# A change to a kernel

A Trainium2 kernel in raw Bass. Each change is traced through the code before it is run; then its result is given, and at the end why.

## The inputs

From the reference program:

~~~python
D_MODEL = 1024
BATCH = 1
SEQ = 256
DEPTH = 2
CHUNK = 64
EPS = 1e-6
N_A = DEPTH // 2
N_B = DEPTH - N_A
A_CHUNK = 128
A_DFF = 2 * D_MODEL
A_GROUPS = 8
A_GROUP_DIM = A_DFF // A_GROUPS
B_HEADS = 16
B_HEAD_DIM = D_MODEL // B_HEADS
N_LEFT_CHUNKS = 8
BAND = (N_LEFT_CHUNKS + 1) * CHUNK
MAX_REL = 256
ATTN_SCALE = B_HEAD_DIM ** -0.5
NEG_INF = -1e30
FFN_HIDDEN = -(-8 * D_MODEL // (3 * 256)) * 256
DEPTH_2 = 1
MEM_LEN = 256
HEAD_DIM = 64
NSA_HEADS = 8
NSA_KV_HEADS = 2
NSA_GROUP = NSA_HEADS // NSA_KV_HEADS
SB_HEADS = 8
MIX_WIDTH = (NSA_HEADS + SB_HEADS) * HEAD_DIM
CMP_LEN = 32
CMP_STRIDE = 16
CMP_HIDDEN = 256
SEL_BLOCK = 64
SEL_TOPK = 16
WINDOW = 512
Q_BLOCK = 128
ROT_DIM = HEAD_DIM // 4
ROPE_THETA = 500000.0
MEM_HEADS = 4
D_FF = 2816
NORM_EPS = 1e-6
NEG = -1e30
FORCE_SCORE = 1e4
KV_W = NSA_KV_HEADS * HEAD_DIM
IN_COLS = sum(IN_SPLITS)
_drawn_inputs = setup_inputs
def setup_inputs(seed=0):
    out = dict(first_inputs(seed))
    for name, value in second_inputs(seed + 1).items():
        if name != "x":
            out[name + "_2"] = value
    return out
def setup_inputs(seed=0):
    import zlib
    import numpy as np
    out = dict(_drawn_inputs(seed))
    spreads = {}
    factors = {'a_sgu_norm': 5.47,
     'kv_norm': 8.0,
     'b_norm': 8.0,
     'b_rel_bias': 5.303,
     'ffn_norm': 2.988,
     'nsa_q_norm_2': 8.0,
     'nsa_kc_norm_2': 8.0,
     'nsa_ks_norm_2': 8.0,
     'nsa_kw_norm_2': 8.0,
     'cmp_pos_k_2': 8.0,
     'cmp_pos_v_2': 3.128,
     'mem_x_norm_2': 8.0,
     'mem_kv_norm_2': 8.0,
     'mem_q_norm_2': 8.0,
     'mem_k_norm_2': 8.0,
     'ffn2_norm_2': 3.257}
    for name, (base, spread) in spreads.items():
        noise = np.random.default_rng([zlib.crc32(name.encode()), seed]).standard_normal(out[name].shape)
        drawn = base * np.exp(spread * noise) if base else spread * noise
        out[name] = __import__('jax').numpy.asarray(drawn.astype(out[name].dtype))
    for name, factor in factors.items():
        out[name] = (out[name] * factor).astype(out[name].dtype)
    return out
~~~

## The kernel

This version passes the check below. Parts that the changes do not touch are left out, as marked.

~~~python
from contextlib import ExitStack
import numpy as np
import concourse.bass as bass
from concourse import mybir
P = 128
F32 = mybir.dt.float32
F32R = mybir.dt.float32r
I32 = mybir.dt.int32
ALU = mybir.AluOpType
ACT = mybir.ActivationFunctionType
AX_X = mybir.AxisListType.X
TOK = 256
# ... lines 13 to 15 left out
HEAD = 64
SCALE = HEAD ** -0.5
# ... lines 18 to 36 left out
BLK = 512
# ... lines 38 to 58 left out
def build(nc, ins, out):
# ... lines 60 to 64 left out
        for c0 in list(range(start, n_cols, BLK)) + list(range(0, start, BLK)):
# ... lines 66 to 71 left out
        for k0 in range(0, rows // P, 2):
# ... lines 73 to 91 left out
    for c0 in (D, D + BLK):
        for k0 in (0, 4):
            units.append((4, BLK, [(0, part(ins["w_kv"], k0 * P, 4, c0, BLK))]))
    U_KQ = len(units)
    for c0 in range(0, D, 256):
# ... lines 97 to 102 left out
    for c0, n in ((BLK, BLK), (0, BLK), (2 * BLK, Z_SQ - 2 * BLK)):
        for k0 in (0, 4):
# ... lines 105 to 107 left out
    for c0 in (Z_SQ, Z_SK):
        units.append((KD, 256, [(0, part(ins["w_in_2"], 0, KD, c0, 256))]))
    U_SV = len(units)
    for k0 in (0, 4):
        units.append((4, BLK, [(0, part(ins["w_in_2"], k0 * P, 4, Z_SV, BLK))]))
    U_SQK.append(len(units))
    for c0 in (Z_SQ + 256, Z_SK + 256):
# ... lines 115 to 118 left out
    for k0 in (4, 6):
# ... lines 120 to 167 left out
    def freed(n):
        if n in ACT_SHARES:
            return s_pfree, ACT_SHARES.index(n) + 1
        before = len([x for x in ACT_FREED if x < n])
        return (s_afree, before + 1) if n in ACT_FREED else (s_tfree, n + 1 - before - len([x for x in ACT_SHARES if x < n]))
# ... lines 173 to 211 left out
    F.append(ffn_numbers())
    T_MIX2 = tile_splits()
    C_MIN = blocks(4)
    N_CSEL = banks(1)
# ... lines 216 to 222 stand in the diff
    PARTS2 = [(0, 0), (1, 0), (0, 1), (1, 1)]
    N_S2, N_P2, N_R2 = [], [], {}
    N_S2.append(banks(2))
    N_S2.append(banks(2))
# ... lines 227 to 262 left out
    ACT_FREED += [n + g for n in N_S2 + N_MX + N_S3 + N_P3 for g in range(2)] + [N_CHT] + N_R3
    ACT_FREED += list(N_R1.values()) + list(N_R2.values())
    with ExitStack() as ctx:
        def sb(name, shape, dt=F32, where=ctx):
            return where.enter_context(nc.sbuf_tensor(name, shape, dt))
        def sem(name):
            return ctx.enter_context(nc.semaphore(name))
        acc = [ctx.enter_context(nc.psum_tensor(f"acc{i}", [P, BLK], F32)) for i in range(4)]
        tb = [ctx.enter_context(nc.psum_tensor(f"turn{i}", [P, BLK], F32)) for i in range(4)]
        def line_up(name, where=ctx):
# ... lines 273 to 279 left out
        xt = [sb("xt0", [P, 2, KD, TOK], F32R)]
        with ExitStack() as s:
            xt.append(sb("xt1", [P, 2, KD, TOK], F32R, where=s))
        with ExitStack() as s:
# ... lines 284 to 286 left out
            mqt = sb("mqt", [P, 4, TOK], where=s)
# ... lines 288 to 295 left out
        upto = sb("upto", [P, P])
        after = sb("after", [P, P])
# ... lines 298 to 316 left out
        with ExitStack() as s:
            ht = sb("ht", [P, 2, FFN_KT, TOK], F32R, where=s)
            sg = sb("sg", [P, 2, TT, FFN_BLK], where=s)
            hh = sb("hh", [P, 2, TT, FFN_BLK], where=s)
        with ExitStack() as s:
            rel = sb("rel", [P, B_HEADS, TOK], where=s)
            qt = sb("qt", [P, KD, TOK], where=s)
            kt_ = sb("kt", [P, KD, TOK], where=s)
# ... lines 325 to 331 left out
        with ExitStack() as s:
            z = sb("z", [P, TT, Z_HELD], where=s)
            line_up("under_stick", s)
            stick = sb("stick", [P, 4, 384], where=s)
            ident_r = sb("ident_r", [P, P], F32R, where=s)
            unseen_r = sb("unseen_r", [P, P], F32R, where=s)
            ahead_r = sb("ahead_r", [P, P], F32R, where=s)
            sqk = sb("sqk", [P, 2, 4, TOK], where=s)
            kkt = sb("kkt", [P, 2, TOK], where=s)
# ... lines 341 to 358 left out
            wgt = sb("wgt", [P, 3, TT, 8], where=s)
            cmx = sb("cmx", [P, 16], where=s)
            csum = sb("csum", [P, 3, 16], where=s)
            mx2 = sb("mx2", [P, 12, 4], where=s)
            nm2 = sb("nm2", [P, 12, 4], where=s)
# ... lines 364 to 371 stand in the diff
            sc3 = sb("sc3", [P, 2, 2, BLK], where=s)
            pt3 = sb("pt3", [P, 2, 2, BLK], where=s)
            mx3 = sb("mx3", [P, 4, 4], where=s)
            nm3 = sb("nm3", [P, 4, 4], where=s)
            sum3 = sb("sum3", [P, TT, 4], where=s)
# ... lines 377 to 381 left out
            squares_out = sb("squares_out", [P, D], where=s)
        nr = work[:, 0:1536].rearrange("p (t h d) -> p t h d", t=TT, d=HEAD)
        cmp_a = work[:, 1536:2048].rearrange("p (c g i) -> p c g i", c=2, g=2)
        cmp_g = work[:, 2048:3072].rearrange("p (c l n) -> p c l n", c=2, l=16)
# ... lines 386 to 391 stand in the diff
        s_loaded = [sem(f"loaded{i}") for i in range(RAW)]
        s_x = [sem(f"x_loaded{t}") for t in range(TT)]
        s_part = [sem(f"first_units_loaded{i}") for i in range(3)]
        s_phi = sem("first_units_high")
# ... lines 396 to 411 left out
        s_turned = sem("bank_filled")
        s_thi = sem("turned_high")
        s_tfree = sem("bank_read")
# ... lines 415 to 442 left out
        s_cused = sem("cmp_weights_used")
        s_cpart = sem("cmp_parts_read")
        s_fold = sem("fold_built")
        s_ckn = sem("cmp_key_normed")
# ... lines 447 to 453 stand in the diff
        s_tri = sem("stick_summed")
        s_sbpv = sem("stick_pv")
        s_sbhi = sem("stick_high")
        s_sbo = sem("stick_low")
# ... lines 458 to 480 left out
        def win_pieces(u):
            return [(slice(k * BLK, (k + 1) * BLK), gain_t[:, 4 * (u % 2) + k:4 * (u % 2) + k + 1]) for k in range(4)]
# ... lines 483 to 489 left out
        def spread(ap, dims):
            return bass.AP(ap.tensor, ap.offset, [list(ap.ap[0])] + dims)
# ... lines 492 to 495 left out
        def _(sp):
# ... lines 497 to 502 left out
            for p, (what, u) in enumerate(loads):
                if p < 2:
                    done = ((s_part[0], s_part[1]), (s_part[2], s_loaded[1]))[p]
                    for i in range(2):
                        sp.dma_start(raw[:, p, i * UNIT // 2:(i + 1) * UNIT // 2].rearrange("p (k n) -> p k n", k=2),
                                     part(ins["a_w_in"], (4 * p + 2 * i) * P, 2, A_DFF, BLK)).then_inc(done[i], 16)
# ... lines 509 to 511 left out
                if (what, u) == ("unit", U_F3):
                    sp.wait_ge(s_tri, 8)
                    sp.dma_start(mq_w, part(ins["mem_wq_2"], 0, KD, 0, 256)).then_inc(s_mqw, 16)
                if (what, u) == ("unit", U_F3 + RAW):
                    sp.wait_ge(s_turned, N_P2[5] + 2)
# ... lines 517 to 533 left out
            for half in range(2):
                cols = slice(half * BLK, (half + 1) * BLK)
                sp.wait_ge(s_read, F[3]["cd"] + 1 + half)
                sp.dma_start(out[0, P:TOK, cols], X[:, 1, cols]).then_inc(s_out, 16)
            sp.wait_ge(s_out, 16 * 3)
        @block.gpsimd
        def _(pool):
# ... lines 541 to 571 left out
            def rsqrt_of(dst, src, n, width, ready, value, done):
                pool.wait_ge(ready, value)
                link(nc.gpsimd.tensor_scalar(src, src, 1.0 / width, EPS, ALU.mult, ALU.add))
                nc.gpsimd.tensor_tensor(dst, src, halfpow[0:src.shape[0], 0:n], ALU.pow).then_inc(done, 1)
                finished[done] = finished.get(done, 0) + 1
                pool.wait_ge(done, finished[done])
# ... lines 578 to 629 left out
            for i, (t, g) in enumerate(OUT_AT):
                pool.wait_ge(s_rs, i + 1)
                nc.gpsimd.tensor_copy(xn[:, t, g * BLK:(g + 1) * BLK].rearrange("p (h d) -> p h d", d=HEAD),
                                      spread(rs1[:, t, 8 * g:8 * g + 8], [[1, 8], [0, HEAD]])).then_inc(s_wide, 1)
            row_rsqrts(2)
            load_gain(G_MEMKV)
            pool.wait_ge(*freed(F[1]["norm"][1][0] + 1))
# ... lines 637 to 660 left out
            def spread_weights(i):
                w, t = PARTS2[i]
                pool.wait_ge(s_wgt, i + 1)
                nc.gpsimd.tensor_copy(xn[:, t, w * BLK:(w + 1) * BLK].rearrange("p (j g d) -> p j g d", j=4, g=2),
                                      spread(wgt[:, w + 1, t, :], [[1, 4], [4, 2], [0, HEAD]])).then_inc(s_wide2, 1)
# ... lines 666 to 677 left out
        def _(act):
            done = [0]
# ... lines 680 to 701 left out
            def high(n, dst):
                act.wait_ge(s_turned, n + 1)
# ... lines 704 to 719 left out
            def ffn(f):
                u0, c0, tr = U_FFN[f][0], F[f]["c"], F[f]["tr"]
                for b in range(FFN_NB):
# ... lines 723 to 727 left out
                    for t in range(TT):
                        nc.scalar.activation(sg[:, b % 2, t, :], acc[2 * ((c0 + b) % 2) + t][:, 0:FFN_BLK],
                                             ACT.Silu, scale=rstd[:, R_FFN[f], t:t + 1]).then_inc(s_silu, 1)
# ... lines 731 to 770 left out
            for b in range(8):
                act.wait_ge(s_used, U_WIN + 2 * b + 2)
                for t in range(TT):
                    last = nc.scalar.activation(uv[:, t, (b + 4) % 8 * BLK:((b + 4) % 8 + 1) * BLK],
                                                acc[2 * ((C_WIN + b) % 2) + t][:], ACT.Gelu,
                                                scale=rstd[:, R_A, t:t + 1])
# ... lines 777 to 805 left out
            def read_sums(t, g):
                n = N_R1[t, g]
                act.wait_ge(s_turned, n + 1)
                nc.scalar.activation(xn[:, t, g * BLK:(g + 1) * BLK], tb[n % 4][:], ACT.Copy).then_inc(s_afree, 1)
# ... lines 810 to 877 left out
            def read_sqk(b, i):
                act.wait_ge(s_used, U_SQK[b] + i + 1)
                dst = (sqt, skt)[i][:, 2 * b:2 * b + 2, :].rearrange("p k n -> p (k n)")
                nc.scalar.activation(dst, acc[2 * i][:], ACT.Copy).then_inc(s_kq, 1)
            def stick_logs(b):
                if b:
                    act.wait_ge(s_sbpv, b)
                for h in range(4):
                    n = N_SB[b] + h
                    act.wait_ge(s_turned, n + 1)
# ... lines 888 to 896 stand in the diff
                nc.scalar.activation(pair(xt_hl(0), 0, 4 + 2 * b), acc[(3, 1)[b]][:], ACT.Copy).then_inc(s_sbhi, 1)
            def exps2(i):
                t, w, js = STEPS2[i]
                nk = keys_of(t)
                for g in range(2):
                    act.wait_ge(s_max, K_SW + 2 * i + g + 1)
                    for e, j in enumerate(js):
                        seg = slice(e * nk, (e + 1) * nk)
                        last = nc.scalar.activation(sc2[:, i % 2, g, seg], tb[(N_S2[i] + g) % 4][:, seg], ACT.Exp,
                                                    scale=SCALE, bias=nm2[:, 2 * i + g, e:e + 1],
                                                    accum_out=sum2[:, w, t, 4 * g + j:4 * g + j + 1])
                    last.then_inc(s_afree, 1)
            def turned_shares(i):
                for g in range(2):
                    n = N_P2[i] + g
                    act.wait_ge(s_turned, n + 1)
                    act.wait_ge(s_pv, K_SW + 2 * i - 1 + g)
                    nc.scalar.activation(pt2[:, g, :], tb[n % 4][:], ACT.Copy).then_inc(s_pfree, 1)
            def exps3(t):
                for half in range(2):
                    act.wait_ge(s_max, K_MATT + 2 * t + half + 1)
                    for j in range(2):
                        seg = slice(j * TOK, (j + 1) * TOK)
                        last = nc.scalar.activation(sc3[:, t, half, seg], tb[(N_S3[t] + half) % 4][:, seg], ACT.Exp,
                                                    scale=eff3[:, t, 2 * j + half:2 * j + half + 1],
                                                    bias=nm3[:, 2 * t + half, j:j + 1],
                                                    accum_out=sum3[:, t, 2 * j + half:2 * j + half + 1])
                    last.then_inc(s_afree, 1)
            def read_weights(w, t):
                n = N_R2[w, t]
                act.wait_ge(s_turned, n + 1)
                nc.scalar.activation(xn[:, t, w * BLK:(w + 1) * BLK], tb[n % 4][:], ACT.Copy).then_inc(s_afree, 1)
            def high_on(t):
                act.wait_ge(*((s_o, 5) if t else freed(N_CO)))
                nc.scalar.activation(xt_rows(0, 0, t, 0), on[:, t, :].rearrange("p (k n) -> p k n", k=4),
                                     ACT.Copy).then_inc(s_onhi, 1)
            def mem_rows(t):
                for q in range(2):
                    n = N_MX[t] + q
                    act.wait_ge(s_turned, n + 1)
                    nc.scalar.activation(sc3[:, t, q, :], tb[n % 4][:], ACT.Copy).then_inc(s_afree, 1)
            def shares3(t):
                for half in range(2):
                    n = N_P3[t] + half
                    act.wait_ge(s_turned, n + 1)
                    nc.scalar.activation(pt3[:, t, half, :], tb[n % 4][:], ACT.Copy).then_inc(s_afree, 1)
            def read_sums3(t):
                n = N_R3[t]
                act.wait_ge(s_turned, n + 1)
                nc.scalar.activation(mo3[:, t, :], tb[n % 4][:, 0:256], ACT.Copy).then_inc(s_afree, 1)
            split_to(U_MIN + 6)
            act.wait_ge(s_built, 3)
            nc.scalar.activation(ident_r[:], ident[:], ACT.Copy).then_inc(s_masks, 1)
            nc.scalar.activation(unseen_r[:], unseen[:], ACT.Copy).then_inc(s_masks, 1)
# ... lines 951 to 981 left out
            act.wait_ge(s_turned, N_CHT + 1)
# ... lines 983 to 989 left out
            last.then_inc(s_afree, 1)
# ... lines 991 to 1004 left out
            nc.scalar.activation(cmp_s, cmp_s, ACT.Exp, scale=SCALE).then_inc(s_cexp, 1)
# ... lines 1006 to 1036 left out
        def _(dve):
            done = [0]
# ... lines 1039 to 1057 left out
            def low(n, m, dst, hi):
# ... lines 1059 to 1062 left out
                V.tensor_tensor(dst, src, hi.bitcast(F32), ALU.subtract).then_inc(s_tfree, 1)
# ... lines 1064 to 1068 left out
            def scaled(src, r, g, t, dst=None, done=None):
# ... lines 1070 to 1072 left out
                V.scalar_tensor_tensor(dst[:, t, :], src[:, t, :], rstd[:, r, t:t + 1], gain_rows[:, g % 2, :],
                                       ALU.mult, ALU.mult).then_inc(s_xn if done is None else done, 1)
# ... lines 1075 to 1110 left out
            def joint_gain():
                for g in (G_FINAL, G_FFN2):
                    dve.wait_ge(s_gain[g % 2], 16 * (g // 2 + g % 2))
                rows = [gain_rows[:, g % 2, :] for g in (G_FINAL, G_FFN2)]
# ... lines 1115 to 1136 left out
            def copy_bank(n, dst, cols=BLK):
                dve.wait_ge(s_turned, n + 1)
                V.tensor_copy(dst, tb[n % 4][:, 0:cols]).then_inc(s_tfree, 1)
# ... lines 1140 to 1161 left out
            def mix_steps(b):
                for pos in MIX_AT.get(b, ()):
                    what, gp, i = MIX_ORDER[pos]
                    n = N_MIX + pos
                    if what == "mix":
                        dve.wait_ge(s_turned, n + 1)
                        V.tensor_tensor(mixed[:], tb[n % 4][:], sgu_gain[:, gp * BLK:(gp + 1) * BLK],
                                        ALU.mult).then_inc(s_tfree, 1)
                        dve.wait_ge(s_tfree, n + 1)
# ... lines 1171 to 1178 left out
            for b in range(8):
# ... lines 1180 to 1190 left out
                if b == 3:
                    V.tensor_reduce(ss[:, 15, :], vss[:], AX_X, ALU.add).then_inc(s_vstat, 1)
# ... lines 1193 to 1228 left out
            def shift(i):
                g, t, js = STEPS1[i]
                nk, nh = keys_of(t), len(js)
                for half in range(2):
                    n = N_S1[i] + half
                    dve.wait_ge(s_turned, n + 1)
                    s3 = sc1[:, i % 2, half, :].rearrange("p (h k) -> p h k", h=nh)
                    V.scalar_tensor_tensor(s3, tb[n % 4][:].rearrange("p (h k) -> p h k", h=nh), SCALE,
                                           rel_bias(t, half, js, nk), ALU.mult, ALU.add).then_inc(s_tfree, 1)
                    dve.wait_ge(*freed(n))
# ... lines 1239 to 1249 left out
            def heads_out(t, g):
                dve.wait_ge(*freed(N_R1[t, g]))
# ... lines 1252 to 1326 left out
            for i in range(2):
                link(V.scalar_tensor_tensor(angr[:, i], turns[:, i], -PI_A, ang[:], ALU.mult, ALU.add))
            link(V.scalar_tensor_tensor(angr[:], turns[:], -PI_B, angr[:], ALU.mult, ALU.add))
            link(V.scalar_tensor_tensor(angr[:], turns[:], -PI_C, angr[:], ALU.mult, ALU.add))
            link(V.tensor_scalar(angr[:, 1], angr[:, 1], 0.5 * np.pi, None, ALU.add))
# ... lines 1332 to 1346 left out
            for t in range(TT):
                r = V.tensor_reduce(hss[:, 12 * t:12 * t + 12], xn[:, t, 0:768].rearrange("p (h d) -> p h d", d=HEAD), AX_X,
                                    ALU.add)
# ... lines 1350 to 1356 left out
            dve.wait_ge(*freed(N_CSEL))
            for i in range(2):
                for g in range(2):
                    V.tensor_tensor(cmp_g[:, i, :, 16 * g:16 * g + N_CMP],
                                    spread(cmp_a[:, i, g, :], [[1, 16], [8, N_CMP]]),
                                    spread(pe_t[:, i, :], [[1, 16], [0, N_CMP]]), ALU.add).then_inc(s_cg, 1)
# ... lines 1363 to 1366 left out
            for t in range(TT):
                for i, (h0, nh, c0) in enumerate(parts):
                    heads = nr[:, t, h0:h0 + nh, :]
                    if i == 0:
                        link(V.tensor_tensor(heads.rearrange("p (j g) d -> p g j d", g=2),
                                             z_heads(t, c0, nh).rearrange("p (g j) d -> p g j d", g=2),
                                             spread(hrs[:, 12 * t:12 * t + 8], [[4, 2], [1, 4], [0, HEAD]]), ALU.mult))
                    else:
                        link(V.tensor_tensor(heads, z_heads(t, c0, nh),
                                             spread(hrs[:, 12 * t + h0:12 * t + h0 + nh], [[1, nh], [0, HEAD]]),
                                             ALU.mult))
                    link(V.tensor_tensor(heads, heads, spread(gain12[:, i, :], [[0, nh], [1, HEAD]]), ALU.mult))
                split_to(U_MIN + 11 + t)
            V.tensor_reduce(fold[:], ident[:].rearrange("p (a c) -> p c a", a=4), AX_X, ALU.add).then_inc(s_fold, 1)
            def rope(x, t, nh, a, b, rows=P):
                x16 = x[:, :, 0:ROT]
                for y, i in ((a, 1), (b, 0)):
                    cs = spread(trig[0:rows, i, t, :, :], [[0, nh], [1, ROT]])
                    link(V.tensor_tensor(y, x16, cs, ALU.mult))
                link(V.tensor_tensor(x[:, :, 0:8], a[:, :, 0:8], b[:, :, 8:16], ALU.subtract))
                return V.tensor_tensor(x[:, :, 8:16], a[:, :, 8:16], b[:, :, 0:8], ALU.add)
            rot_a = xn[:, 0, 0:192].rearrange("p (h d) -> p h d", d=ROT)
            rot_b = xn[:, 0, 192:384].rearrange("p (h d) -> p h d", d=ROT)
            for t in range(TT):
                r = rope(nr[:, t], t, 12, rot_a, rot_b)
                if t == 0:
# ... lines 1393 to 1402 stand in the diff
                V.tensor_copy(dst, tb[(N_HEADS + i) % 4][:].rearrange("p (j t n) -> p j t n", j=2, t=2)
                              ).then_inc(s_tfree, 1)
            copy_bank(N_HEADS + 2, kkt[:].rearrange("p k n -> p (k n)"))
            stick_low(0)
            def per_head(ap):
                return spread(ap, [[1, 8], [0, HEAD]])
# ... lines 1409 to 1411 left out
            rows = cmp_s.rearrange("p (r n) -> p r n", n=16)
            def compressed_heads():
                n = N_CKV
                dve.wait_ge(s_turned, n + 1)
                V.tensor_copy(kcn[:, 2, :], tb[n % 4][0:32, 0:HEAD]).then_inc(s_tfree, 1)
                dve.wait_ge(*freed(n))
# ... lines 1418 to 1424 stand in the diff
                dve.wait_ge(s_hrs, 2)
                link(V.tensor_scalar(kcn[:, 0, :], kcn[:, 2, :], hrs[0:32, 24:25], None, ALU.mult))
                link(V.tensor_tensor(kcn[:, 0, :], kcn[:, 0, :], gain12[0:32, 3, :], ALU.mult))
                link(rope(kcn[:, 0:1, :], 2, 1, on[0:32, 0:1, 0:ROT], on[0:32, 1:2, 0:ROT], 32))
                V.tensor_copy(kcn[:, 1, :], kcn[:, 0, :]).then_inc(s_ckn, 1)
            def turned_keys():
                dve.wait_ge(s_turned, N_CKT + 1)
                for g in range(2):
                    rows, cols = slice(64 * g, 64 * g + 64), slice(16 * g, 16 * g + 16)
                    last = V.tensor_copy(kct[rows, cols], tb[N_CKT % 4][rows, cols])
                last.then_inc(s_tfree, 1)
            def compressed_scores():
                dve.wait_ge(s_turned, N_CS + 1)
                both = tb[N_CS % 4][:, 0:256].rearrange("p (t j g n) -> p g t j n", t=2, j=4, g=2)
                for g in range(2):
                    last = V.tensor_tensor(shares[:, :, g], both[:, g], spread(cmp_add[:], [[16, 2], [0, 4], [1, 16]]), ALU.add)
                last.then_inc(s_tfree, 1)
                dve.wait_ge(*freed(N_CS))
                link(V.tensor_reduce(cmx[:], rows, AX_X, ALU.max))
                V.tensor_tensor(rows, rows, spread(cmx[:], [[1, 16], [0, 16]]), ALU.subtract).then_inc(s_cmx, 1)
            def compressed_shares():
                dve.wait_ge(s_cexp, 1)
                for g in range(2):
                    p4 = shares[:, :, g]
                    V.tensor_tensor(p4, p4, spread(cmp_keep[:], [[16, 2], [0, 4], [1, 16]]), ALU.mult).then_inc(s_cp, 1)
                dve.wait_ge(s_cp, 2)
                link(V.tensor_reduce(csum[:, 0, :], rows, AX_X, ALU.add))
# ... lines 1452 to 1454 left out
                link(V.tensor_tensor(wgt[:, 0], spread(gate[:, 0, 0:1], [[24, 2], [3, 8]]),
                                     spread(csum[:, 2, :], [[8, 2], [1, 8]]), ALU.mult))
                V.tensor_tensor(rows, rows, spread(wgt[:, 0, 0, 0:1], [[1, 16], [0, 16]]), ALU.mult).then_inc(s_cp, 1)
                copy_bank(N_CP, cmp_st, 256)
                split_to(U_MOUT + 3)
            def compressed_out():
                dve.wait_ge(s_turned, N_CO + 1)
                V.tensor_tensor(on[:, 0, :], tb[N_CO % 4][:], on[:, 0, :], ALU.add).then_inc(s_tfree, 1)
                dve.wait_ge(s_turned, N_CO + 2)
                dve.wait_ge(s_swr, 3)
                V.tensor_tensor(on[:, 1, :], tb[(N_CO + 1) % 4][:], xn[:, 1, 0:BLK], ALU.add).then_inc(s_tfree, 1)
            def largest(n, nh, mx, nm):
                dve.wait_ge(s_turned, n + 1)
                link(V.tensor_reduce(mx, tb[n % 4][:].rearrange("p (h k) -> p h k", h=nh), AX_X, ALU.max))
                V.tensor_scalar(nm, mx, -SCALE, None, ALU.mult).then_inc(s_max, 1)
# ... lines 1470 to 1473 left out
            def shares2(i):
                for g in range(2):
                    if i:
                        dve.wait_ge(s_pv, K_SW + 2 * i - 1 + g)
                    copy_bank(N_P2[i] + g, pt2[:, g, :])
            def part_weights(w, t):
                dve.wait_ge(*freed(N_S2[(w, 3 + 2 * w)[t]] + 1))
                link(V.reciprocal(rs2[:, w, t], sum2[:, w, t]))
                V.tensor_tensor(wgt[:, w + 1, t], spread(gate[:, t, w + 1:w + 2], [[3, 8]]), rs2[:, w, t], ALU.mult
                                ).then_inc(s_wgt, 1)
            def part_out(w, t):
                dve.wait_ge(*freed(N_R2[w, t]))
# ... lines 1486 to 1488 left out
            def sum_out(t):
# ... lines 1490 to 1492 left out
                else:
                    dve.wait_ge(*freed(N_CO + 1))
                    V.tensor_tensor(on[:, 1, :], on[:, 1, :], xn[:, 1, BLK:D], ALU.add).then_inc(s_o, 1)
# ... lines 1496 to 1499 left out
            def memory_keys():
# ... lines 1501 to 1503 left out
                V.tensor_reduce(sums.rearrange("p (t h) -> p t h", t=TT), squared, AX_X, ALU.add).then_inc(s_hsq, 1)
                link(V.tensor_tensor(heads, heads, spread(mgain[:, 1, :], [[0, TT], [0, 4], [1, HEAD]]), ALU.mult))
                dve.wait_ge(s_hrs, 3)
                V.tensor_tensor(heads, heads, spread(mrs[:, 8:16], [[4, TT], [1, 4], [0, HEAD]]), ALU.mult).then_inc(s_mq, 1)
            def memory_queries(t):
                dve.wait_ge(s_mqd, t + 1)
                raw_q = acc[t][:, 0:256].rearrange("p (h d) -> p h d", d=HEAD)
                V.tensor_tensor(mqk[:, t, 0:4, :], raw_q, spread(mgain[:, 0, :], [[0, 4], [1, HEAD]]), ALU.mult
                                ).then_inc(s_mq, 1)
                link(V.tensor_copy(msq[:, t, 0:4, :], raw_q))
            def query_squares(t):
# ... lines 1515 to 1517 left out
                link(V.tensor_reduce(sums, msq[:, t, 4:8, :], AX_X, ALU.add))
                dve.wait_ge(s_rstd, RSQRTS.index((R_MEMX, t)) + 1)
                V.scalar_tensor_tensor(sums, sums, rx, spread(rx, [[0, 4]]), ALU.mult, ALU.mult).then_inc(s_hsq, 1)
            def query_scale(t):
                rx = rstd[:, R_MEMX, t:t + 1]
                dve.wait_ge(s_hrs, 4 + t)
                link(V.scalar_tensor_tensor(eff3[:, t, :], mrs[:, 4 * t:4 * t + 4], SCALE, spread(rx, [[0, 4]]), ALU.mult,
                                            ALU.mult))
            def turned_queries(t):
                n = N_MQT[t]
                dve.wait_ge(s_turned, n + 1)
                V.tensor_copy(mqt[:, 0:2, t * P:(t + 1) * P], tb[n % 4][:, 0:256].rearrange("p (k n) -> p k n", k=2)
                              ).then_inc(s_tfree, 1)
            def shift3(t):
                for half in range(2):
                    n = N_S3[t] + half
                    mx = mx3[:, 2 * t + half, 0:2]
                    dve.wait_ge(s_turned, n + 1)
                    link(V.tensor_reduce(mx, tb[n % 4][:].rearrange("p (h k) -> p h k", h=2), AX_X, ALU.max))
# ... lines 1537 to 1540 left out
            def sums3(t):
                dve.wait_ge(*freed(N_S3[t] + 1))
                link(V.reciprocal(rs3[:, t, :], sum3[:, t, :]))
                V.tensor_copy(mo3[:, t, :].rearrange("p (h d) -> p h d", d=HEAD),
                              spread(rs3[:, t, :], [[1, 4], [0, HEAD]])).then_inc(s_wide3, 1)
            def memory_out(t):
                dve.wait_ge(*freed(N_R3[t]))
                dve.wait_ge(s_pv, K_MATT + 2 * t + 2)
                V.tensor_tensor(mo3[:, t, :], acc[2 + t][:, 0:256], mo3[:, t, :], ALU.mult).then_inc(s_o, 1)
            def memory_sum(t, half):
                dve.wait_ge(*((s_half, 7) if (t, half) == (0, 1) else (s_md, 1 + t + t * half)))
                cols = slice(half * BLK, (half + 1) * BLK)
                last = V.tensor_tensor(X[:, t, cols], acc[2 * ((C_MEMO + half) % 2) + t][:], X[:, t, cols], ALU.add)
# ... lines 1554 to 1556 left out
                    dve.wait_ge(s_dch, chain[0])
                else:
                    last.then_inc((s_row, s_read)[t], 1)
                    dve.wait_ge((s_row, s_read)[t], (7, C_MEMO + 1 + half)[t])
                if (t, half) == (0, 0):
# ... lines 1562 to 1567 stand in the diff
            stick_low(1)
            part_weights(0, 0)
            shares2(0)
            split_to(U_MOUT + 1)
            shift2(2)
# ... lines 1573 to 1631 left out
        def _(pe):
            mm = nc.tensor.matmul
            def take(n):
                if n >= 4:
                    pe.wait_ge(*freed(n - 4))
                return tb[n % 4]
            def turn(n, sources, before=None):
# ... lines 1639 to 1643 left out
                last.then_inc(s_turned, 1)
# ... lines 1645 to 1665 left out
            def by_columns_start(u0, c, src, tr, hooks={}, quarters=False):
                for t in range(TT):
                    tok = slice(t * P, (t + 1) * P)
                    if not quarters:
                        pe.wait_ge(*freed(tr[t][0] + 1))
                    for i in range(4):
                        u, b, k0 = u0 + i, c + i // 2, 4 * (i % 2)
                        if (t, i) in hooks:
                            hooks[t, i]()
                        if quarters:
                            pe.wait_ge(*freed(tr[t][0] + i % 2))
# ... lines 1677 to 1734 left out
            def ffn(f, g, tail, hooks={}, late=False, quarters=False):
# ... lines 1736 to 1748 left out
                by_rows_all(ud, FFN_NB, F[f]["cd"], ht_hl, lambda i: pe.wait_ge(*freed(tr[i][0])),
                            lambda: turn_hidden(FFN_NB - 1), tail, final=f == 3)
            def mix_steps(b):
                for pos in MIX_AT.get(b, ()):
# ... lines 1753 to 1755 left out
                    if what == "mix":
# ... lines 1757 to 1760 left out
                        last.then_inc(s_turned, 1)
# ... lines 1762 to 1783 left out
            pe.wait_ge(*freed(T_NORM_A[0][0]))
# ... lines 1785 to 1790 left out
            pe.wait_ge(*freed(T_NORM_A[0][0] + 1))
# ... lines 1792 to 1794 left out
            for t in range(TT):
                pe.wait_ge(*freed(T_NORM_A[0][0] + 2 + t))
# ... lines 1797 to 1804 left out
            def mixed_turned(i):
                pe.wait_ge(*freed(N_MIX + MIX_ORDER.index(("tr", i // 2, i % 2))))
# ... lines 1807 to 1822 left out
            def scores(i):
# ... lines 1824 to 1827 left out
                for e, j in enumerate(js):
                    for half in range(2):
                        rows = slice(HEAD * half, HEAD * half + HEAD)
                        last = mm(banks2[half][:, e * nk:(e + 1) * nk], qt[rows, j, t * P:(t + 1) * P], kt_[rows, j, 0:nk],
                                  start=True, stop=True)
                        if e == len(js) - 1:
                            last.then_inc(s_turned, 1)
# ... lines 1835 to 1838 left out
            def values(i):
# ... lines 1840 to 1843 left out
                for half in range(2):
                    pe.wait_ge(*freed(N_P1[i] + half))
# ... lines 1846 to 1874 left out
            pe.wait_ge(*freed(T_Q[1][0] + 1))
# ... lines 1876 to 1933 left out
            def sqk_tile(b, i, e):
# ... lines 1935 to 1937 left out
                for k in range(KD):
                    last = product(acc[2 * i][:, e * TOK:(e + 1) * TOK], weights(u, k, 256, e * P, P),
# ... lines 1940 to 1942 left out
            def compressed_inputs():
                bank = take(N_CSEL)
                for i in range(2):
                    for g in range(2):
                        for odd in range(2):
                            for t in range(TT):
                                c0 = (2 * i + g) * P + t * HEAD
                                z0 = (Z_KC, Z_VC)[i] + g * HEAD
# ... lines 1951 to 1982 stand in the diff
                    mm(o[:, c0:c0 + TOK], z[:, 0, v0:v0 + HEAD], stick[:, h, 0:TOK], start=True, stop=False)
                    last = mm(o[:, c0 + P:c0 + TOK], z[:, 1, v0:v0 + HEAD], stick[:, h, TOK:384], start=False, stop=True)
                last.then_inc(s_sbpv, 1)
            def compressed_unit(n):
                i, at = n // 2, raw_at["cmp", n]
                pe.wait_ge(s_loaded[at], arrived["cmp", n])
                for l in range(8):
                    rows = slice(32 * (l % 4), 32 * (l % 4) + 32)
                    last = mm(acc[0][rows, i * CMP_HID:(i + 1) * CMP_HID], cmp_g[:, i, 8 * (n % 2) + l, :],
# ... lines 1992 to 2001 left out
            def turned_hidden():
# ... lines 2003 to 2005 left out
                for i in range(2):
                    for m in range(2):
                        last = mm(b[:, (2 * i + m) * 32:(2 * i + m + 1) * 32], hidp[:, i, m * P:(m + 1) * P], fold[:],
                                  start=True, stop=True)
                last.then_inc(s_turned, 1)
            def compressed_heads():
                pe.wait_ge(*freed(N_CHT))
                b = take(N_CKV)
                for m in range(2):
                    last = mm(b[0:32, 0:HEAD], hid[:, m, :], w2[:, 0, m, :], start=m == 0, stop=m == 1)
                last.then_inc(s_turned, 1)
                b = take(N_CKV + 1)
                for m in range(2):
                    last = mm(b[:, 0:HEAD], hidrep[:, m, :], w2[:, 1, m, :], start=m == 0, stop=m == 1)
                last.then_inc(s_turned, 1)
            def compressed_keys():
                pe.wait_ge(s_ckn, 1)
                b = take(N_CKT)
                nc.tensor.transpose(b[:, 0:32], kcn[:, 0:2, :], ident[0:32, 0:32]).then_inc(s_turned, 1)
            def compressed_scores():
                pe.wait_ge(*freed(N_CKT))
                b = take(N_CS)
                for t in range(TT):
                    for j in range(4):
                        c0 = 32 * (4 * t + j)
                        last = mm(b[:, c0:c0 + 32], z[:, t, j * P:(j + 1) * P], kct[:], start=True, stop=True)
                last.then_inc(s_turned, 1)
            def compressed_shares():
# ... lines 2034 to 2038 left out
                last.then_inc(s_turned, 1)
            def compressed_out():
                pe.wait_ge(*freed(N_CP))
                for t in range(TT):
                    b = take(N_CO + t)
                    for j in range(4):
                        last = mm(b[:, j * P:(j + 1) * P], vbd[:, 2 * j:2 * j + 2, :].rearrange("p h d -> p (h d)"),
                                  cmp_st[:, t * P:(t + 1) * P], start=True, stop=True)
                    last.then_inc(s_turned, 1)
            def scores2(i):
# ... lines 2049 to 2051 left out
                for e, j in enumerate(js):
                    for g in range(2):
                        rows = slice(HEAD * g, HEAD * g + HEAD)
                        mm(banks2[g][:, e * nk:(e + 1) * nk], z[rows, t, j * P:(j + 1) * P], kkt[rows, w, 0:nk],
                           start=e == 0, stop=False)
                for bank in banks2:
                    mm(bank[:].rearrange("p (h k) -> p h k", h=nh)[:, :, nk - P:nk], ident_r[:],
                       spread(ahead_r[:], [[0, nh], [1, P]]), start=False, stop=True).then_inc(s_turned, 1)
            def turn_shares2(i):
                for g in range(2):
                    pe.wait_ge(*freed(N_S2[i] + g))
                    turn(N_P2[i] + g, [sc2[:, i % 2, g, e * P:(e + 1) * P] for e in range(4)])
            def values2(i):
# ... lines 2065 to 2068 left out
                for g in range(2):
                    pe.wait_ge(*freed(N_P2[i] + g))
# ... lines 2071 to 2175 left out
            def memory_query(t, between=None):
# ... lines 2177 to 2181 left out
                for k in range(KD):
                    if k == 4 and between:
                        between()
                    if k % 4 == 0:
                        pe.wait_ge(*freed(N_MX[t] + k // 4))
# ... lines 2187 to 2189 left out
            def memory_scores(t):
                pe.wait_ge(*freed(N_MQT[t]))
                two = [take(N_S3[t] + half) for half in range(2)]
                for j in range(2):
                    for half in range(2):
                        rows = slice(HEAD * half, HEAD * half + HEAD)
                        last = mm(two[half][:, j * TOK:(j + 1) * TOK], mqt[rows, j, t * P:(t + 1) * P], mqt[rows, 2 + j, :],
                                  start=True, stop=True)
                        if j == 1:
                            last.then_inc(s_turned, 1)
            def memory_turn(t):
                for half in range(2):
                    pe.wait_ge(*freed(N_S3[t] + half))
                    turn(N_P3[t] + half, [sc3[:, t, half, e * P:(e + 1) * P] for e in range(4)])
            def memory_values(t):
                for half in range(2):
                    pe.wait_ge(*freed(N_P3[t] + half))
# ... lines 2207 to 2284 left out
~~~

## The check

Each version is built for the chip and then run in the instruction-level simulator with its race detector on. The run must end, and the outputs must be finite and agree with the reference within bounds. A version can fail by a data race, a semaphore race, a deadlock, NaN or inf, wrong values, a read of memory that it has not written, or a refusal by the build. The simulator fills memory that was never written with NaN and refuses most reads of bytes that still belong to an earlier tile.

## Change 1, to the kernel above

~~~diff
--- before.py
+++ after.py
@@ -216,7 +216,7 @@
     N_SB = [banks(4)]
     N_HEADS = banks(3)
     N_SB.append(banks(4))
-    ACT_FREED = [n + h for n in N_SB for h in range(4)]
+    ACT_FREED = []
     C_MKV = blocks(1)
     STEPS2 = [(0, 0, (0, 1, 2, 3)), (0, 1, (0, 1, 2, 3))] + [(1, w, js) for w in range(2) for js in ((0, 1), (2, 3))]
     K_SW = 12
@@ -364,8 +364,7 @@
             sum2 = sb("sum2", [P, 2, TT, 8], where=s)
             rs2 = sb("rs2", [P, 2, TT, 8], where=s)
             line_up("under_pt2", s)
-            pt2 = sb("pt2", [P, 2, BLK], where=s)
-            vbd = sb("vbd", [P, 8, HEAD], where=s)
+            zc = sb("zc", [P, 4, 384], where=s)
             hidp = sb("hidp", [P, 2, CMP_HID], where=s)
             fold = sb("fold", [P, 32], where=s)
         with ExitStack() as s:
@@ -386,6 +385,9 @@
         sc2 = work[:, 0:2048].rearrange("p (b e n) -> p b e n", b=2, e=2)
         on = work[:, 2048:3072].rearrange("p (t n) -> p t n", t=TT)
         cmp_s, cmp_st = hidp[:, 0, :], hidp[:, 1, :]
+        zc_flat = zc[:].rearrange("p h n -> p (h n)")
+        pt2 = zc_flat[:, 0:2 * BLK].rearrange("p (g n) -> p g n", g=2)
+        vbd = zc_flat[:, 2 * BLK:3 * BLK].rearrange("p (h d) -> p h d", d=HEAD)
         sqt, skt = sqk[:, 0], sqk[:, 1]
         mq_w = sqk[:].rearrange("p i k n -> p (i k) n")
         memo_w = work[:, 0:2048].rearrange("p (k n) -> p k n", k=2)
@@ -447,7 +449,9 @@
         s_cmx = sem("cmp_shifted")
         s_cexp = sem("cmp_exp")
         s_cp = sem("cmp_probs")
-        s_afree = sem("stick_weights")
+        s_afree = sem("bank_read_by_act")
+        s_zc = sem("stick_scores_copied")
+        s_stw = sem("stick_weights")
         s_pfree = sem("turned_shares_copied")
         s_masks = sem("stick_masks")
         s_sp = sem("stick_logs")
@@ -888,9 +892,8 @@
                     nc.scalar.activation(stick[:, h, :], tb[n % 4][:, 0:384], ACT.Softplus, scale=SCALE).then_inc(s_sp, 1)
             def stick_weights(b):
                 for h in range(4):
-                    act.wait_ge(s_tri, 4 * b + h + 1)
-                    nc.scalar.activation(stick[:, h, :], tb[(N_SB[b] + h) % 4][:, 0:384], ACT.Exp,
-                                         scale=SCALE).then_inc(s_afree, 1)
+                    act.wait_ge(*freed(N_SB[b] + h))
+                    nc.scalar.activation(stick[:, h, :], stick[:, h, :], ACT.Exp, scale=SCALE).then_inc(s_stw, 1)
             def stick_high(b):
                 act.wait_ge(s_used, U_SQK[1] + 2)
                 act.wait_ge(s_sbpv, b + 1)
@@ -1393,10 +1396,22 @@
                     link(r)
                 else:
                     r.then_inc(s_hn, 1)
+            def stick_copies(b):
+                for h in range(4):
+                    n = N_SB[b] + h
+                    dve.wait_ge(s_sp, 4 * b + h + 1)
+                    V.tensor_copy(zc[:, h, :], tb[n % 4][:, 0:384]).then_inc(s_zc, 1)
+            def stick_adds(b):
+                for h in range(4):
+                    dve.wait_ge(s_zc, 4 * b + h + 1)
+                    dve.wait_ge(s_tri, 4 * b + h + 1)
+                    V.tensor_tensor(stick[:, h, :], tb[(N_SB[b] + h) % 4][:, 0:384], zc[:, h, :], ALU.add).then_inc(s_tfree, 1)
             def stick_low(b):
                 dve.wait_ge(s_sbhi, b + 1)
                 V.tensor_tensor(pair(xt_hl(0), 1, 4 + 2 * b), acc[(3, 1)[b]][:], pair(xt_hl(0), 0, 4 + 2 * b).bitcast(F32),
                                 ALU.subtract).then_inc(s_sbo, 1)
+            stick_copies(0)
+            stick_adds(0)
             for i in range(2):
                 dve.wait_ge(s_turned, N_HEADS + i + 1)
                 dst = z[:, :, 2 * i * P:2 * (i + 1) * P].rearrange("p t (j n) -> p j t n", j=2)
@@ -1418,7 +1433,7 @@
                 link(V.tensor_tensor(kcn[:, 0, :], kcn[:, 2, :], kcn[:, 2, :], ALU.mult))
                 V.tensor_reduce(hss[0:32, 24:25], kcn[:, 0, :], AX_X, ALU.add).then_inc(s_hsq, 1)
                 dve.wait_ge(s_turned, n + 2)
-                V.tensor_tensor(vbd[:].rearrange("p (j g) d -> p j g d", g=2),
+                V.tensor_tensor(vbd.rearrange("p (j g) d -> p j g d", g=2),
                                 spread(tb[(n + 1) % 4][:], [[0, 4], [0, 2], [1, HEAD]]),
                                 spread(heads_of[:], [[1, 4], [4, 2], [0, HEAD]]), ALU.mult).then_inc(s_tfree, 1)
             def compressed_keys():
@@ -1562,6 +1577,8 @@
                     dve.wait_ge(s_gain[G_FFN3 % 2], 16 * (G_FFN3 // 2 + G_FFN3 % 2))
                 V.tensor_tensor(xn[:, t, cols], X[:, t, cols], gain_rows[:, G_FFN3 % 2, cols], ALU.mult
                                 ).then_inc((s_xnh, s_xn)[half], 1)
+            stick_copies(1)
+            stick_adds(1)
             shift2(0)
             split_to(U_MIN + 13)
             shift2(1)
@@ -1951,32 +1968,28 @@
                                 last = mm(bank[odd * HEAD:(odd + 1) * HEAD, c0:c0 + HEAD],
                                           z[:, t, z0:z0 + HEAD], ident[:, odd::2], start=True, stop=True)
                 last.then_inc(s_turned, 1)
-            def stick_group(j, two, stop):
-                diagonal = spread(unseen_r[:], [[0, 2], [1, P]])
-                for c0, n, k0 in ((0, TOK, 0), (TOK, P, P)):
-                    for half in range(2):
-                        rows = slice(HEAD * half, HEAD * half + HEAD)
-                        mm(two[half][:, c0:c0 + n], skt[rows, j, k0:k0 + P], sqt[rows, j, TOK - n:TOK],
-                           start=k0 == 0, stop=False)
-                return [mm(bank[:].rearrange("p (a n) -> p a n", a=2)[:, :, 0:P], ident_r[:], diagonal, start=False, stop=stop)
-                        for bank in two]
             def stick_scores(b):
                 pe.wait_ge(s_masks, 3)
+                diagonal = spread(unseen_r[:], [[0, 2], [1, P]])
                 for j in range(2):
                     two = [take(N_SB[b] + 2 * j + half) for half in range(2)]
-                    for last in stick_group(2 * b + j, two, True):
-                        last.then_inc(s_turned, 1)
+                    for c0, n, k0 in ((0, TOK, 0), (TOK, P, P)):
+                        for half in range(2):
+                            rows = slice(HEAD * half, HEAD * half + HEAD)
+                            mm(two[half][:, c0:c0 + n], skt[rows, 2 * b + j, k0:k0 + P], sqt[rows, 2 * b + j, TOK - n:TOK],
+                               start=k0 == 0, stop=False)
+                    for bank in two:
+                        mm(bank[:].rearrange("p (a n) -> p a n", a=2)[:, :, 0:P], ident_r[:], diagonal, start=False, stop=True
+                           ).then_inc(s_turned, 1)
             def stick_sums(b, j):
-                two = [tb[(N_SB[b] + 2 * j + half) % 4] for half in range(2)]
-                pe.wait_ge(s_sp, 4 * b + 2 * j + 2)
-                stick_group(2 * b + j, two, False)
-                for half in range(2):
-                    h = 2 * j + half
-                    mm(two[half][:, 0:384], upto[:], stick[:, h, :], start=False, stop=False)
-                    mm(two[half][:, P:TOK], after[:], stick[:, h, TOK:384], start=False, stop=True).then_inc(s_tri, 1)
+                pe.wait_ge(s_zc, 4 * b + 2 * j + 2)
+                for h in (2 * j, 2 * j + 1):
+                    bank = tb[(N_SB[b] + h) % 4]
+                    mm(bank[:, 0:384], upto[:], stick[:, h, :], start=True, stop=False)
+                    mm(bank[:, P:TOK], after[:], stick[:, h, TOK:384], start=False, stop=True).then_inc(s_tri, 1)
             def stick_values(b):
                 for h in range(4):
-                    pe.wait_ge(*freed(N_SB[b] + h))
+                    pe.wait_ge(s_stw, 4 * b + h + 1)
                     half, c0 = h % 2, (h // 2) * TOK
                     v0 = AT_SV + (4 * b + h) * HEAD
                     o = acc[(3, 1)[b]][HEAD * half:HEAD * half + HEAD, :]
~~~

### Trace

1. Hunks in order.
- `ACT_FREED` starts empty, so the eight N_SB banks move from `s_afree` to `s_tfree`.
- `pt2` [P,2,512] and `vbd` [P,8,64] give way to `zc` [P,4,384].
- `pt2` and `vbd` become views of `zc`.
- Semaphores `s_zc` and `s_stw` are added, and the string name of `s_afree` changes.
- `stick_weights` on ScalarE runs Exp in place on `stick` and increments `s_stw`.
- VectorE gains `stick_copies` and `stick_adds`. They run for b=0 before the N_HEADS copies, and for b=1 before `shift2(0)`.
- `vbd[:]` becomes `vbd`.
- On TensorE, `stick_group` is folded into `stick_scores`, `stick_sums` starts the bank afresh, and `stick_values` waits on `s_stw`.

2. Space and views. The old pair held 1024 + 512 = 1536 fp32 columns and `zc` holds 4*384 = 1536, so both are 6144 bytes. `hidp` keeps its address. `pt2` covers columns 0..1023 as (2,512) and `vbd` covers 1024..1535 as (8,64). Printed uses such as `pt2[:, g, :]` and `vbd[:, 2*j:2*j+2, :].rearrange(...)` are slices that work on a view, and the one `vbd[:].rearrange` was edited.

3. Does `s_tfree` still count banks in order? `freed(n)` gives n+1 less the ScalarE banks below n, so VectorE must free in n order. Printed numbering is N_CSEL, N_SB[0] (4), N_HEADS (3), N_SB[1] (4), then N_S2. Let N_SB[0] = s: the sticks are s..s+3, the heads s+4..s+6, the sticks s+7..s+10, and N_S2[0] starts at s+11. VectorE runs `dve.wait_ge(*freed(N_CSEL))` earlier, then adds(0) with four increments, two head copies, `copy_bank(N_HEADS + 2, ...)`, adds(1) with four increments, then `shift2(0)`. The order matches. `s_afree` loses eight increments and `ACT_FREED` loses the same eight entries.

4. Data path for b=0, h=0. ScalarE Softplus reads bank s and increments `s_sp` to 1. VectorE waits `s_sp, 1`, copies the bank to `zc[:,0]`, and `s_zc` becomes 1. TensorE waits `s_zc` >= 2 for j=0, so softplus and copies of both banks are complete. It then overwrites bank s with `start=True` over 0:384 and accumulates over 128:256, and `s_tri` becomes 1. VectorE waits on `s_zc` and `s_tri` and writes `stick[:,0]` as bank plus `zc`. Both matmuls reading `stick[:,0]` precede that `s_tri`; the Trainium skill's TensorE page states that matmuls complete in program order. ScalarE waits `freed(s)` and runs Exp in place, `s_stw` becomes 1, and TensorE values wait for it. Last trip, b=1, h=3: `s_sp`, `s_zc`, `s_tri` and `s_stw` all reach 8 and `stick_sums(1,1)` waits `s_zc` 8. Every threshold agrees.

5. Is the value unchanged? Formerly the bank held masked scores plus both triangular products, then exp(SCALE*x). Now `zc` holds scores with the diagonal mask added once (`stop=True` in `stick_scores`), and the bank holds only the products. Their fp32 sum is the same quantity up to rounding. The Exp keeps `scale=SCALE` for that same sum. `start=True` covers the 384 columns later read, so no recomputed score remains in the bank to be counted twice.

6. PSUM contention. The PSUM page of the Trainium skill makes same-bank accesses by two engines an error, two readers included. Softplus and copy both read bank h, but the copy waits for that softplus. The later sums wait for the copies, the adds wait for `s_tri`, and the next `take` waits for `s_tfree`. `tensor_tensor` has one PSUM and one SBUF input, both starting at partition 0, with fp32 output in SBUF: legal.

7. `stick` and `zc` reused for b=1. `stick_logs(1)` waits `s_sbpv` 1, after values(0), which follow `s_stw` 4, which follow adds(0). `stick_copies(1)` waits `s_sp` 5, so `zc` reads are finished through the same chain.

8. Could `vbd` be filled before `stick_copies(1)` overwrites columns 1024..1535? VectorE's `compressed_heads` is only defined above the calls. Printed calls begin with `stick_copies(1)`, and its call falls in the omitted part after `shift2(2)`, which is later on that queue. For `pt2`, `shares2(0)` has no `s_pv` wait, but its `copy_bank` waits for turned bank N_P2[0]. That turn follows ScalarE's exps2(0), which waits on `s_max` from `shift2(0)`, issued after adds(1). The reads of `zc` are therefore complete.

9. Can VectorE block TensorE at b=0? All copies need `s_sp` 4, hence all of `stick_scores(0)` and `stick_logs(0)`, neither needing the heads. Head turn s+4 takes a stick bank needing `s_tri` 1, as before, and s+6 needs `s_tri` 3, so `stick_sums(0,1)` already preceded the third head. If heads 0 and 1 come between the sums, adds 0 and 1 free their banks first. Weight splitting: w_in_2 units run +0..+5, +6..+7, +8..+9 and +10..+11. VectorE reached `split_to(U_MIN + 12)` before the new calls, so projections between the sums have had their VectorE split calls.

10. At b=1, scores need s+3..s+6 freed, all done before adds(1). ScalarE's `stick_high(0)` precedes `stick_low(0)`, independent of the b=1 scores. A cycle could come from `stick_sums(1,1)` queued behind something waiting for `shift2(0)`, such as turned shares, or from a ScalarE wait on `s_max` ahead of `stick_logs(1)`. Those call orders are left out; printed lines show no such cycle.

11. Removed waits. `stick_sums` lost `s_sp`, implied by `s_zc`. `stick_weights` lost `s_tri`, implied by the add's `s_tfree`. `stick_values` swapped bank release for `s_stw`, matching the new writer. SP's `s_tri, 8` guarded `sqk` before the `mq_w` load. The last `sqk` readers are now the scores, earlier than `s_tri` 8, so that guard is more than enough.

12. What lies under `zc`? Its first write is now at `stick_copies(0)`, earlier than `shares2(0)`. The scopes before it overlay the same addresses, and the body of `line_up` is left out. The printed earlier-phase buffers (`ht`, `hh`, `rel`, `qt`) belong to work whose result feeds the w_in_2 projections that `s_sp` follows. A longer-lived overlay cannot be excluded from printed lines.

13. Weighing: no certain fault was found. The riskiest new access is the early write of `zc` at `stick_copies(0)`, held behind `dve.wait_ge(s_sp, 4 * b + h + 1)`. The aliasing with `vbd` and `pt2` is closed by the VectorE call order together with the waits traced in step 8. The remaining doubts are a hidden overlay (a race) and hidden queue order (a deadlock). The forecast is a pass.

Verdict before the run: it passes the check (chance of passing: 79 in 100).

### Result

The version passed the check.

## Why change 1 passed

A near version failed with a data race:

~~~text
PsumBankConflict: PSUM bank conflict (core 0): DVE READ(turn2) and the earlier Activation READ(turn2) both use PSUM bank 6, partitions 0-31, and nothing orders them: the earlier instruction is Activation instruction #439 and engine DVE is only synchronized with Activation instructions through #436.
Prior Instruction I-1775 : ACT Activation wait:S[bank_filled]>=111 out=[dt.float32@stick_set:[[1536, 128], [1, 384]]] in=[dt.float32@turn2_set:[[512, 128], [1, 384]], 0, 0.125, 0] func=ActivationFunctionType.Softplus  update:S[stick_logs]++1
[cut]
~~~

From that version to this one:

~~~diff
--- before.py
+++ after.py
@@ -1400,5 +1400,5 @@
                 for h in range(4):
                     n = N_SB[b] + h
-                    dve.wait_ge(s_turned, n + 1)
+                    dve.wait_ge(s_sp, 4 * b + h + 1)
                     V.tensor_copy(zc[:, h, :], tb[n % 4][:, 0:384]).then_inc(s_zc, 1)
             def stick_adds(b):
@@ -1983,6 +1983,5 @@
                            ).then_inc(s_turned, 1)
             def stick_sums(b, j):
-                for done in (s_sp, s_zc):
-                    pe.wait_ge(done, 4 * b + 2 * j + 2)
+                pe.wait_ge(s_zc, 4 * b + 2 * j + 2)
                 for h in (2 * j, 2 * j + 1):
                     bank = tb[(N_SB[b] + h) % 4]
~~~

The change could most easily have broken at the second reader of each stick bank. ScalarE's Softplus reads `tb[n % 4]`, and `stick_copies` now has VectorE read the same 384 columns. Two reads carry no data dependence, yet the PSUM page says that any two different engines on one bank × quadrant must be ordered, reads against reads included.

`dve.wait_ge(s_sp, 4 * b + h + 1)` provides that order, because `s_sp` is incremented by the Softplus of the same h.

The near version waited on `s_turned, n + 1`, the same event that releases the Softplus. Its message names the DVE READ and the Activation READ of turn2 in bank 6. The earlier one, I-1775, is a Softplus waiting for `bank_filled` >= 111, so n = 110 and 110 % 4 = 2. DVE was synchronized with Activation only through #436, and that Softplus is #439.

The new wait also makes TensorE's single wait sufficient. `s_zc` >= 4b + 2j + 2 now implies `s_sp` >= 4b + 2j + 2, so the `start=True` matmuls overwrite a bank only after both readers have finished. Each add then waits for `s_tri` before it reads the bank.

On a chip. No chip run of this version is shown, and a pass in the simulator leaves that open.

The trace in hindsight. The forecast was right. Step 6 decided it: "Softplus and copy both read bank h, but the copy waits for that softplus", the pair in the near version's message. Step 11's "implied by `s_zc`" covers the dropped TensorE wait. The recount agrees: 1536 columns on both sides, eight banks moved, and `s_zc`, `s_sp`, `s_tri` and `s_stw` each reaching 8. Steps 8 (where `compressed_heads` is called), 9 and 10 (TensorE and ScalarE call order) and 12 (what `line_up("under_pt2", s)` places) rested on left-out lines. The pass settles for the simulator that no queue cycle and no reported overlay race exists there.

To carry over. When a change adds a second engine reading a PSUM bank, check that a wait of one reader implies that the other has completed; a shared wait on the bank being filled does not order two reads.
